# Rebalancing SBUF slots between the wide activation pool and the general tile pool

A Trainium2 kernel in Tile, reviewed for correctness before it was run.

## The reference

~~~python
import math
import jax, jax.numpy as jnp
from jax import lax
import numpy as np
D_MODEL = 1024
BATCH = 1
SEQ = 512
DEPTH = 2
POOL_WIDTH = D_MODEL // 4
FOURIER_WIDTH = D_MODEL // 4
ATTN_WIDTH = D_MODEL // 2
POOL_WINDOWS = (2, 4, 8, 16)
N_POOL_GROUPS = len(POOL_WINDOWS)
POOL_GROUP_DIM = POOL_WIDTH // N_POOL_GROUPS
N_FOURIER_GROUPS = 4
FOURIER_GROUP_DIM = FOURIER_WIDTH // N_FOURIER_GROUPS
ATTN_HEADS = 4
ATTN_HEAD_DIM = ATTN_WIDTH // (2 * ATTN_HEADS)
ATTN_V_DIM = 2 * ATTN_HEAD_DIM
Q_BLOCK = 128
D_FF = 2816
IN_COLS = POOL_WIDTH + FOURIER_WIDTH + 3 * ATTN_WIDTH
NORM_EPS = 1e-6
kernel_name = "hybrid_pool_fourier_diffattn_macaron_encoder"
def alibi_slopes(n_heads):
    return jnp.array([2.0 ** (-8.0 * (i + 1) / n_heads) for i in range(n_heads)], dtype=jnp.float32)
def lambda_init_fn(layer_idx):
    return 0.8 - 0.6 * math.exp(-0.3 * layer_idx)
def rmsnorm(x, g):
    xf = x.astype(jnp.float32)
    y = xf * lax.rsqrt(jnp.mean(xf * xf, axis=-1, keepdims=True) + NORM_EPS)
    return (y * g.astype(jnp.float32)).astype(x.dtype)
def swiglu(x, w_gate, w_up, w_down):
    return (jax.nn.silu(x @ w_gate) * (x @ w_up)) @ w_down
def pool_mixer(a, pool_w, pool_scale):
    B, S, _ = a.shape
    af = a.reshape(B, S, N_POOL_GROUPS, POOL_GROUP_DIM).astype(jnp.float32)
    prefix = jnp.concatenate(
        [jnp.zeros((B, 1, N_POOL_GROUPS, POOL_GROUP_DIM), jnp.float32), jnp.cumsum(af, axis=1)], axis=1)
    t = jnp.arange(S)
    outs = []
    for g, w in enumerate(POOL_WINDOWS):
        left = w // 2
        right = w - 1 - left
        hi = jnp.minimum(t + right + 1, S)
        lo = jnp.maximum(t - left, 0)
        pg = prefix[:, :, g]
        win_sum = jnp.take(pg, hi, axis=1) - jnp.take(pg, lo, axis=1)
        cnt = (hi - lo).astype(jnp.float32)[None, :, None]
        outs.append(win_sum / cnt - af[:, :, g])
    m = jnp.stack(outs, axis=2).astype(a.dtype)
    y = jnp.einsum('bsgc,gcd->bsgd', m, pool_w).reshape(B, S, POOL_WIDTH)
    return y * pool_scale
def fourier_mixer(f, fourier_w):
    B, S, _ = f.shape
    f4 = f.reshape(B, S, N_FOURIER_GROUPS, FOURIER_GROUP_DIM).astype(jnp.float32)
    y = jnp.real(jnp.fft.fft2(f4, axes=(1, 3), norm='ortho'))
    y = y.astype(f.dtype).reshape(B, S, FOURIER_WIDTH)
    return y @ fourier_w
def diff_attention(q, k, v, lam, lam_init, head_norm):
    B, S = q.shape[0], q.shape[1]
    n_blk = S // Q_BLOCK
    scale = ATTN_HEAD_DIM ** -0.5
    slopes = alibi_slopes(ATTN_HEADS)
    kpos = jnp.arange(S, dtype=jnp.float32)
    qb = q.reshape(B, n_blk, Q_BLOCK, ATTN_HEADS, 2, ATTN_HEAD_DIM).transpose(1, 0, 2, 3, 4, 5)
    def one_block(args):
        q_blk, i = args
        qpos = (i * Q_BLOCK + jnp.arange(Q_BLOCK)).astype(jnp.float32)
        bias = -slopes[:, None, None] * jnp.abs(qpos[:, None] - kpos[None, :])
        s = jnp.einsum('bqhjd,bkhjd->bhjqk', q_blk, k).astype(jnp.float32) * scale + bias[None, :, None]
        p = jax.nn.softmax(s, axis=-1)
        attn = p[:, :, 0] - lam.astype(jnp.float32) * p[:, :, 1]
        return jnp.einsum('bhqk,bkhe->bqhe', attn.astype(v.dtype), v)
    o = lax.map(one_block, (qb, jnp.arange(n_blk)))
    o = o.transpose(1, 0, 2, 3, 4).reshape(B, S, ATTN_HEADS, ATTN_V_DIM)
    o = rmsnorm(o, head_norm.reshape(ATTN_HEADS, ATTN_V_DIM)) * (1.0 - lam_init)
    return o.reshape(B, S, ATTN_WIDTH)
def setup_inputs(seed: int = 0) -> dict:
    key = jax.random.key(seed)
    ks = jax.random.split(key, 24)
    f32 = jnp.float32
    def nrm(k, shape, fan_in):
        return jax.random.normal(k, shape, f32) * (fan_in ** -0.5)
    def gain(k, shape):
        return 1.0 + 0.05 * jax.random.normal(k, shape, f32)
    return {
        "x": jax.random.normal(ks[0], (BATCH, SEQ, D_MODEL), f32),
        "ffn1_norm": gain(ks[1], (DEPTH, D_MODEL)),
        "ffn1_w_gate": nrm(ks[2], (DEPTH, D_MODEL, D_FF), D_MODEL),
        "ffn1_w_up": nrm(ks[3], (DEPTH, D_MODEL, D_FF), D_MODEL),
        "ffn1_w_down": nrm(ks[4], (DEPTH, D_FF, D_MODEL), D_FF),
        "mix_norm": gain(ks[5], (DEPTH, D_MODEL)),
        "w_in": nrm(ks[6], (DEPTH, D_MODEL, IN_COLS), D_MODEL),
        "pool_w": nrm(ks[7], (DEPTH, N_POOL_GROUPS, POOL_GROUP_DIM, POOL_GROUP_DIM), POOL_GROUP_DIM),
        "pool_scale": gain(ks[8], (DEPTH, POOL_WIDTH)),
        "fourier_w": nrm(ks[9], (DEPTH, FOURIER_WIDTH, FOURIER_WIDTH), FOURIER_WIDTH),
        "lam_q1": 0.1 * jax.random.normal(ks[10], (DEPTH, ATTN_HEAD_DIM), f32),
        "lam_k1": 0.1 * jax.random.normal(ks[11], (DEPTH, ATTN_HEAD_DIM), f32),
        "lam_q2": 0.1 * jax.random.normal(ks[12], (DEPTH, ATTN_HEAD_DIM), f32),
        "lam_k2": 0.1 * jax.random.normal(ks[13], (DEPTH, ATTN_HEAD_DIM), f32),
        "attn_head_norm": gain(ks[14], (DEPTH, ATTN_WIDTH)),
        "w_out": nrm(ks[15], (DEPTH, D_MODEL, D_MODEL), D_MODEL),
        "ffn2_norm": gain(ks[16], (DEPTH, D_MODEL)),
        "ffn2_w_gate": nrm(ks[17], (DEPTH, D_MODEL, D_FF), D_MODEL),
        "ffn2_w_up": nrm(ks[18], (DEPTH, D_MODEL, D_FF), D_MODEL),
        "ffn2_w_down": nrm(ks[19], (DEPTH, D_FF, D_MODEL), D_FF),
        "final_norm": gain(ks[20], (D_MODEL,)),
    }
def reference(x, ffn1_norm, ffn1_w_gate, ffn1_w_up, ffn1_w_down, mix_norm, w_in, pool_w, pool_scale,
              fourier_w, lam_q1, lam_k1, lam_q2, lam_k2, attn_head_norm, w_out,
              ffn2_norm, ffn2_w_gate, ffn2_w_up, ffn2_w_down, final_norm):
    B, S, _ = x.shape
    c0 = POOL_WIDTH
    c1 = c0 + FOURIER_WIDTH
    c2 = c1 + ATTN_WIDTH
    c3 = c2 + ATTN_WIDTH
    for l in range(DEPTH):
        h = rmsnorm(x, ffn1_norm[l])
        x = x + 0.5 * swiglu(h, ffn1_w_gate[l], ffn1_w_up[l], ffn1_w_down[l])
        h = rmsnorm(x, mix_norm[l])
        p = h @ w_in[l]
        a = p[..., :c0]
        f = p[..., c0:c1]
        q = p[..., c1:c2].reshape(B, S, ATTN_HEADS, 2, ATTN_HEAD_DIM)
        k = p[..., c2:c3].reshape(B, S, ATTN_HEADS, 2, ATTN_HEAD_DIM)
        v = p[..., c3:].reshape(B, S, ATTN_HEADS, ATTN_V_DIM)
        lam_init = lambda_init_fn(l)
        lam = (jnp.exp(jnp.sum(lam_q1[l].astype(jnp.float32) * lam_k1[l].astype(jnp.float32)))
               - jnp.exp(jnp.sum(lam_q2[l].astype(jnp.float32) * lam_k2[l].astype(jnp.float32)))
               + lam_init)
        y_pool = pool_mixer(a, pool_w[l], pool_scale[l])
        y_four = fourier_mixer(f, fourier_w[l])
        y_attn = diff_attention(q, k, v, lam, lam_init, attn_head_norm[l]).astype(x.dtype)
        y = jnp.concatenate([y_pool, y_four, y_attn], axis=-1) @ w_out[l]
        x = x + y
        h = rmsnorm(x, ffn2_norm[l])
        x = x + 0.5 * swiglu(h, ffn2_w_gate[l], ffn2_w_up[l], ffn2_w_down[l])
    return rmsnorm(x, final_norm)
_drawn_inputs = setup_inputs
def setup_inputs(seed=0):
    import zlib
    import numpy as np
    out = dict(_drawn_inputs(seed))
    spreads = {}
    factors = {'lam_k1': 2.683}
    for name, (base, spread) in spreads.items():
        noise = np.random.default_rng([zlib.crc32(name.encode()), seed]).standard_normal(out[name].shape)
        drawn = base * np.exp(spread * noise) if base else spread * noise
        out[name] = __import__('jax').numpy.asarray(drawn.astype(out[name].dtype))
    for name, factor in factors.items():
        out[name] = (out[name] * factor).astype(out[name].dtype)
    return out
~~~

## The kernel before

This version deadlocked:

~~~text
DeadlockException: Deadlock detected!
Tile hi119_4904 (needed by I-4906, InstActivation from kernel.py::71) is waiting for a slot of tag 'hi' of pool 'whi' (bufs=4); all of that tag's slots are held by hi115_4564, hi116_4724, hi117_4730, hi118_4898.
Tile g_520_4787 (needed by I-4791, InstTensorTensor from kernel.py::72) is waiting for a slot of tag 'g' of pool 'gen' (bufs=54); all of that tag's slots are held by cs_424_4400, g_494_4656, g_495_4657, g_517_4784, g_518_4785, g_519_4786, kh_503_4684, kh_506_4693, kl_504_4685, kl_507_4694, qs_502_4683, qs_505_4692, tab_435_4426, tab_436_4427, tab_437_4428, tab_438_4429, tab_439_4430, th_482_4623, th_485_4632, th_488_4641, th_491_4650, tl_483_4624, tl_486_4633, tl_489_4642, tl_492_4651, vh_427_4410, vh_429_4414, vh_431_4418, vh_433_4422, vl_428_4411, vl_430_4415, vl_432_4419, vl_434_4423, xh_25 [cut]
Tile pad_547_4875 (needed by I-4876, InstMemset from kernel.py::501) is waiting for a slot of tag 't' of pool 'act' (bufs=3); all of that tag's slots are held by pad_543_4858, win_545_4863, win_546_4865.
Tile st94_5206 (needed by I-5207, InstDMACopy from kernel.py::118) is waiting for a slot of tag 'st' of pool 'stage' (bufs=8); all of that tag's slots are held by st86_4562, st87_4722, st88_4728, st89_4896, st90_4902, st91_5101, st92_5107, st93_5200.
[cut]
~~~

~~~python
import math
import numpy as np
import concourse.bass as bass
from concourse import mybir
from concourse.masks import make_identity
F32 = mybir.dt.float32
F32R = mybir.dt.float32r
I32 = mybir.dt.int32
AF = mybir.ActivationFunctionType
ALU = mybir.AluOpType
PSUM = bass.MemoryType.PSUM
ADD, SUB, MUL, MAX = ALU.add, ALU.subtract, ALU.mult, ALU.max
P = 128
D = 1024
S = 512
L = 2
DFF = 2816
NF = DFF // P
KT = D // P
NK = KT // 2
NPAIR = NF // 2
CHUNKS = ((0, 4), (4, 8), (8, 11))
TH = S // 2
AHEAD = 3
RAWS = 5
NH = 4
EPS = 1e-6
POOL_WINDOWS = (2, 4, 8, 16)
SLOPES = [2.0 ** (-8.0 * (h + 1) / NH) for h in range(NH)]
NT = S // 2 + 2
NG = 54
NWARM = 5
ORDER = (
    "P0 N L P1 E1 P2 E0 S01 S11 S13 E2 V0 S03 S00 S10 S12 S22 S02 S21 T0 V1 GD VE TD T1 X0 S23 S20 Y0 P3 "
    "T2 PD X1 E3 Y1 A GH S30 S32 AE0 AE1 F PL0 X2 S31 S33 PL1 FE0 T3 W0a FE1 Y2 FG0 W1a FG1 TB X3 FD1 FD0 "
    "Y3 W0b W1b W2 W3"
).split()
C_FFN1, C_MIX, C_FFN2, C_FIN = 0, 16, 32, 48
C_PS, C_HN, C_IC, NSMALL = 56, 60, 68, 100
ON_VECTOR = set("AE0 AE1 FE0 FE1 M0 M1 M2 M3 P1 P2 R3 S01 S02 S21 S31 S33 V1 W3 X0 X3 Y2 Y3".split())
ON_SCALAR = set("S01 S03 S10 S11 S12 S20 S30 S32 S33".split())
def build(tc, xt, gu, dn, qk, wv, wfa, wo, pw, fw, small, lamv, alibi, dft_c, dft_s, out):
    nc = tc.nc
    V, A, G, T = nc.vector, nc.scalar, nc.gpsimd, nc.tensor
    with (
        tc.tile_pool(name="const", bufs=1) as cp,
        tc.tile_pool(name="stage", bufs=8) as stp,
        tc.tile_pool(name="whi", bufs=4) as whp,
        tc.tile_pool(name="wlo", bufs=4) as wlp,
        tc.tile_pool(name="act", bufs=3) as atp,
        tc.tile_pool(name="gen", bufs=NG) as gp,
        tc.tile_pool(name="col", bufs=1) as colp,
        tc.tile_pool(name="psum", bufs=8, space=PSUM) as pp,
    ):
        cnt = [0]
        def g(dt=F32, w=S, name="g"):
            cnt[0] += 1
            return gp.tile([P, w], dt, tag="g", name=f"{name}_{cnt[0]}")
        def col(w, name, bufs):
            cnt[0] += 1
            return colp.tile([P, w], F32, tag=name, bufs=bufs, name=f"{name}_{cnt[0]}")
        def bank(name):
            cnt[0] += 1
            return pp.tile([P, S], F32, tag="b", name=f"{name}_{cnt[0]}")
        def wide(name):
            cnt[0] += 1
            return atp.tile([P, 1024], F32, tag="t", name=f"{name}_{cnt[0]}")
        def f(t):
            return t.bitcast(F32)
        def split(src, hi, lo, lo_eng=None):
            A.activation(hi, src, AF.Copy)
            (lo_eng or V).tensor_tensor(lo, src, f(hi), SUB)
        def mm3(o, lh, ll, rh, rl, start, stop):
            T.matmul(o, lh, rh, start=start, stop=False)
            T.matmul(o, lh, rl, start=False, stop=False)
            T.matmul(o, ll, rh, start=False, stop=stop)
        raws, recipes = [], []
        def raw(src, w=1024, plus=None):
            raws.append((src, w, plus))
            return len(raws) - 1
        def operand_of(t, w=1024, eng=V, then=None):
            recipes.append((t, w, eng, then))
        for l in range(L):
            for n in range(2):
                i = 2 * l + n
                if n:
                    src = {f"P{h}": qk[l, h] for h in range(NH)}
                    src |= {"V0": wv[l, 0], "V1": wv[l, 1], "A": wfa[l, 1], "F": wfa[l, 0]}
                    src |= {"W0a": wo[l, 0], "W1a": wo[l, 1], "W2": wo[l, 2], "W3": wo[l, 3]}
                    for x in ORDER:
                        if x in src:
                            for z in range(2):
                                operand_of(raw(src[x][:, z * 1024 : (z + 1) * 1024]), eng=V if x in ON_VECTOR else G)
                for c0, c1 in CHUNKS:
                    tail = []
                    for u in range(c0, c1):
                        a11, a21, a22, a12 = [gu[i, u][:, q * 1024 : (q + 1) * 1024] for q in range(4)]
                        if raws:
                            t, t11 = raw(a21, plus=a22), raw(a11)
                        else:
                            t11, t = raw(a11), raw(a21, plus=a22)
                        t12, t22 = raw(a12), raw(a22)
                        head = [(t, a11), (t11, a21)]
                        for x, then in (head if recipes else head[::-1]) + tail + [(t, a12), (t11, None), (t12, None)]:
                            operand_of(x, then=then)
                        tail = [(t22, None), (t, None)]
                    for x, then in tail:
                        operand_of(x, then=then)
                    for m in range(KT):
                        w = 2 * (c1 - c0) * P
                        operand_of(raw(dn[i, m][:, 2 * c0 * P : 2 * c1 * P], w), w)
        tiles, ready = {}, {}
        pos = [0, 0, 0]
        def load(upto):
            while pos[1] < min(len(raws), upto):
                src, w, plus = raws[pos[1]]
                st = stp.tile([P, 1024], F32, tag="st", name=f"st{pos[1]}")
                nc.sync.dma_start(st[:, 0:w], src)
                if plus is not None:
                    G.dma_start(st[:, 0:w], plus, accum_op=ADD)
                tiles[pos[1]] = st
                pos[1] += 1
        def produce(i, parts=1):
            src, w, eng, then = recipes[i]
            load(src + RAWS)
            t = tiles[src]
            hi = whp.tile([P, 1024], F32R, tag="hi", name=f"hi{i}")
            lo = wlp.tile([P, 1024], F32R, tag="lo", name=f"lo{i}")
            q = w // parts
            for j in range(parts):
                s = slice(j * q, (j + 1) * q)
                split(t[:, s], hi[:, s], lo[:, s], eng)
            if then is not None:
                G.dma_start(t[:, 0:w], then, accum_op=ADD)
            ready[i] = hi, lo
        def operand():
            i = pos[0]
            pos[0] += 1
            while pos[2] < min(len(recipes), i + AHEAD + 1):
                produce(pos[2])
                pos[2] += 1
            return ready.pop(i)
        def weights():
            return (*operand(), *operand())
        sm = cp.tile([P, NSMALL], F32, name="sm")
        nc.sync.dma_start(sm, small)
        X = [cp.tile([P, S], F32, name=f"x{k}") for k in range(KT)]
        for k in range(KT):
            nc.sync.dma_start(X[k], xt[k])
            if k % 2:
                load(min(k // 2 + 1, 2 + (k > 6)))
        al = cp.tile([P, 896], F32, name="al")
        ident = cp.tile([P, P], F32, name="ident")
        make_identity(nc, ident)
        ones = cp.tile([P, P], F32R, name="ones")
        onef = cp.tile([P, P], F32, name="onef")
        V.memset(onef, 1.0)
        V.tensor_copy(ones, onef)
        warm = g(w=1, name="warm")
        A.activation(warm, onef[:, 0:1], AF.Silu)
        idle0, idle = g(), g(F32R)
        V.memset(idle0, 0.0)
        V.tensor_copy(idle, idle0)
        wb = bank("idle")
        for n in range(NWARM):
            T.matmul(wb, ones, idle, start=n == 0, stop=n == NWARM - 1)
        zf = [cp.tile([P, P], F32, name=f"zf{i}") for i in range(2)]
        for z in zf:
            G.memset(z, 0.0)
        C5 = 1.5 ** 0.2
        D0 = C5 ** (1.0 / 3.0)
        GUESS = 519526879.0 + round(math.log2(D0) * 2.0 ** 23)
        def rsqrt(ss, n, act):
            v = g(name="v")
            if act:
                A.activation(v, ss, AF.Copy, bias=-0.5 * EPS, scale=-0.5 / n)
            else:
                V.tensor_scalar(v, ss, -0.5 / n, -0.5 * EPS, MUL, ADD)
            return rsqrt_of(v, act)
        def rsqrt_of(v, act, w=S):
            y = g(w=w, name="y")
            t = g(w=w, name="t")
            def square():
                if act:
                    A.activation(t, y, AF.Square)
                else:
                    V.tensor_tensor(t, y, y, MUL)
            V.tensor_scalar(y.bitcast(I32), v.bitcast(I32), -0.5, GUESS, MUL, ADD)
            square()
            V.tensor_tensor(t, t, v, MUL)
            V.scalar_tensor_tensor(y, t, 1.5 * D0 * D0, y, ADD, MUL)
            square()
            V.tensor_tensor(t, t, v, MUL)
            V.scalar_tensor_tensor(t, t, 2.5 / C5**3, t, ADD, MUL)
            V.scalar_tensor_tensor(y, t, 1.875 / C5, y, ADD, MUL)
            return y
        def total(hi, lo):
            b = bank("ss")
            T.matmul(b, ones, hi, start=True, stop=False)
            T.matmul(b, ones, lo, start=False, stop=True)
            return b
        class Norm:
            def __init__(self, c):
                self.c, self.h, self.l, self.acc, self.r = c, {}, {}, None, None
            def feed(self, k):
                self.scaled(k)
                self.squared(k)
            def scaled(self, k):
                gain = sm[:, self.c + k : self.c + k + 1]
                self.h[k], self.l[k] = g(F32R, name="xh"), g(F32R, name="xl")
                V.tensor_scalar(self.h[k], X[k], gain, None, MUL)
                V.scalar_tensor_tensor(self.l[k], X[k], gain, f(self.h[k]), MUL, SUB)
            def squared(self, k):
                sq = g(name="sq")
                A.activation(sq, X[k], AF.Square)
                if self.acc is None:
                    self.acc = sq
                else:
                    (V if k == KT - 1 else G).tensor_tensor(self.acc, self.acc, sq, ADD)
            def end(self):
                if self.r is None:
                    hi, lo = g(F32R), g(F32R)
                    split(self.acc, hi, lo)
                    self.r = rsqrt(total(hi, lo), D, False)
        class PairNorm(Norm):
            def __init__(self, c):
                super().__init__(c)
                self.b, self.x = {}, {}
            def scaled(self, k):
                gain = sm[:, self.c + k : self.c + k + 1]
                self.b[k] = g(name="xg")
                A.activation(self.b[k], X[k], AF.Copy, scale=gain)
                if k % 2 == 0:
                    return
                b1, b2 = self.b.pop(k - 1), self.b.pop(k)
                c0, c1 = slice(0, TH), slice(TH, S)
                ta, tb = g(name="ta"), g(name="tb")
                V.tensor_tensor(ta[:, c0], b1[:, c0], b1[:, c1], SUB)
                V.tensor_tensor(ta[:, c1], b1[:, c1], b2[:, c1], SUB)
                V.tensor_tensor(tb[:, c0], ta[:, c1], b1[:, c0], SUB)
                V.tensor_tensor(tb[:, c1], b2[:, c0], tb[:, c0], ADD)
                one = g(F32R, name="xo")
                split(b1[:, c0], one[:, c0], one[:, c1])
                res = {1: (one[:, c0], one[:, c1])}
                for src, js in ((ta, (5, 7)), (tb, (6, 4)), (b2, (2, 3))):
                    hi, lo = g(F32R, name="xh"), g(F32R, name="xl")
                    split(src, hi, lo)
                    for j, c in zip(js, (c0, c1)):
                        res[j] = hi[:, c], lo[:, c]
                self.x[k // 2] = res
        class Final:
            def __init__(self):
                self.acc, self.xg = None, {}
                self.one = g(w=2, name="one")
                V.memset(self.one, 1.0)
            def feed(self, k):
                sq = g(name="sq")
                A.activation(sq, X[k], AF.Square)
                gain = sm[:, C_FIN + k : C_FIN + k + 1]
                self.xg[k] = g(name="xg")
                A.activation(self.xg[k], X[k], AF.Copy, scale=gain)
                if self.acc is None:
                    self.acc = sq
                elif k < KT - 1:
                    G.tensor_tensor(self.acc, self.acc, sq, ADD)
                else:
                    self.last = sq
            def columns(self, sq):
                b = bank("ss")
                for i in range(4):
                    T.matmul(b[:, i : i + 1], sq[:, i * P : (i + 1) * P], self.one[:, 0:1], start=True, stop=True)
                return b[:, 0:4]
            def finish(self):
                v = g(w=4, name="v")
                V.tensor_scalar(v, self.columns(self.acc), -0.5 / D, -0.5 * EPS, MUL, ADD)
                V.scalar_tensor_tensor(v, self.columns(self.last), -0.5 / D, v, MUL, ADD)
                y = rsqrt_of(v, False, 4)
                r = bank("r")
                dg = g(name="dg")
                for i in range(4):
                    s = slice(i * P, (i + 1) * P)
                    V.tensor_scalar(dg[:, s], ident, y[:, i : i + 1], None, MUL)
                    T.matmul(r[:, s], onef, dg[:, s], start=True, stop=True)
                for k in range(KT):
                    t = g(name="out")
                    V.tensor_tensor(t, r, self.xg[k], MUL)
                    (nc.sync if k % 2 else nc.scalar).dma_start(out[k], t)
        def pair(b, w, rh, rl, ks=range(KT), steps=((0, 4), (4, 7), (7, 8))):
            w0h, w0l, w1h, w1l = w
            order = [(k, z) for q in steps for z in range(2) for k in range(*q) if k in ks]
            for k, z in order:
                wh, wl = (w0h, w0l) if k < 4 else (w1h, w1l)
                s = slice((2 * (k % 4) + z) * P, (2 * (k % 4) + z + 1) * P)
                mm3(b[z], wh[:, s], wl[:, s], rh[k], rl[k], k == 0, k == KT - 1)
        def halves(x):
            return x.rearrange("p (z n) -> p z n", z=2)
        class Unit:
            def __init__(self, nm):
                self.nm = nm
            def product(self, q, j, start, stop):
                wh, wl = operand()
                k = {"skip_group_check": True}
                for p in range(NK):
                    xh, xl = self.nm.x[p][j]
                    for z in range(2):
                        s = slice((2 * p + z) * P, (2 * p + z + 1) * P)
                        o = q[:, z * TH : (z + 1) * TH]
                        T.matmul(o, wh[:, s], xh, start=start and p == 0 and z == 0, stop=False, **k)
                        T.matmul(o, wl[:, s], xh, start=False, stop=False, **k)
                        T.matmul(o, wh[:, s], xl, start=False, stop=stop and p == NK - 1 and z == 1, **k)
            def head(self, swapped=False):
                self.qe, self.qa = bank("qe"), bank("qa")
                for q, j in ((self.qa, 1), (self.qe, 5)) if swapped else ((self.qe, 5), (self.qa, 1)):
                    self.product(q, j, True, True)
                self.q1 = g(name="q1")
                A.activation(self.q1, self.qa, AF.Copy)
            def middle(self):
                self.qb, self.qg = bank("qb"), bank("qg")
                self.product(self.qb, 6, True, True)
                self.product(self.qg, 7, True, True)
                self.y, self.v, self.w22 = g(name="y"), g(name="v"), g(name="w22")
                V.tensor_tensor(self.y, self.qb, self.q1, ADD)
                V.tensor_tensor(self.v, self.qe, self.y, ADD)
                V.tensor_tensor(self.w22, self.qg, self.v, SUB)
                self.product(self.qa, 2, False, True)
                self.nm.end()
                r = self.nm.r
                self.r = [r[:, i * TH : (i + 1) * TH].unsqueeze(1).to_broadcast([P, 2, TH]) for i in range(2)]
                self.t = [halves(wide("t")) for _ in range(2)]
                V.tensor_tensor(self.t[0][:, :, 0:TH], halves(self.qa), self.r[0], MUL)
                V.tensor_tensor(self.t[1][:, :, TH:S], halves(self.w22), self.r[1], MUL)
            def tail(self):
                self.product(self.qg, 4, False, True)
                w21, w12 = g(name="w21"), g(name="w12")
                V.tensor_tensor(w21, self.qg, self.y, SUB)
                V.tensor_tensor(self.t[1][:, :, 0:TH], halves(w21), self.r[0], MUL)
                a1 = self.hidden(self.t[1])
                self.product(self.qe, 3, False, True)
                V.tensor_tensor(w12, self.qe, self.y, ADD)
                V.tensor_tensor(self.t[0][:, :, TH:S], halves(w12), self.r[1], MUL)
                return [self.hidden(self.t[0]), a1]
            def hidden(self, t):
                A.activation(t[:, 0], t[:, 0], AF.Silu)
                V.tensor_tensor(t[:, 0], t[:, 0], t[:, 1], MUL)
                h, lo = g(F32R, name="ah"), g(F32R, name="al")
                split(t[:, 0], h, lo)
                return h, lo
        def ffn(nm, nxt, first=False):
            for c0, c1 in CHUNKS:
                act, last = [], None
                for u in range(c0, c1):
                    unit = Unit(nm)
                    unit.head(first and u == 0)
                    if first and u == 0:
                        for k in range(KT):
                            nm.squared(k)
                    if last:
                        act += last.tail()
                    unit.middle()
                    last = unit
                act += last.tail()
                n = 2 * (c1 - c0)
                for m in range(KT):
                    wh, wl = operand()
                    b = bank("dn")
                    for j in range(n):
                        s = slice(j * P, (j + 1) * P)
                        mm3(b, wh[:, s], wl[:, s], *act[j], j == 0, j == n - 1)
                    V.scalar_tensor_tensor(X[m], b, 0.5, X[m], MUL, ADD)
                    if c1 == NPAIR:
                        nxt.feed(m)
        def mixer(l, nm, nxt):
            lam0 = 0.8 - 0.6 * math.exp(-0.3 * l)
            yh, yl = {}, {}
            Y_POOL, Y_HEAD, Y_FOUR = (0, 1), (2, 3, 4, 7), (5, 6)
            def emit_y(i, src, eng=None):
                yh[i], yl[i] = g(F32R, name="yh"), g(F32R, name="yl")
                split(src, yh[i], yl[i], eng)
            def proj():
                w = weights()
                b = [bank("pp0"), bank("pp1")]
                pair(b, w, nm.h, nm.l)
                return b
            def qk_parts(h, b):
                tq, tk = g(name="tq"), g(name="tk")
                V.scalar_tensor_tensor(tq, b[0], 0.125 / SLOPES[h], nm.r, MUL, MUL)
                V.tensor_tensor(tk, b[1], nm.r, MUL)
                res = []
                for j in range(2):
                    a, o = slice(64 * j, 64 * j + 64), slice(64 - 64 * j, 128 - 64 * j)
                    qs, kh, kl = g(F32R, name="qs"), g(F32R, name="kh"), g(F32R, name="kl")
                    A.activation(qs[a], tq[a], AF.Copy)
                    A.activation(kh[a], tk[a], AF.Copy)
                    V.tensor_tensor(qs[o], tq[a], f(qs)[a], SUB)
                    V.tensor_tensor(kl[a], tk[a], f(kh)[a], SUB)
                    A.activation(kh[o], tk[a], AF.Copy)
                    A.activation(kl[o], f(kl)[a], AF.Copy)
                    res.append((qs, kh, kl))
                return res
            def scores(h, qt, res):
                u = 384 - P * qt
                mx, nb, rs, rc = col(2, "mx", 4), col(2, "nb", 4), col(2, "rs", 4), col(3, "rc", 4)
                sc = []
                for j in range(2):
                    qs, kh, kl = res[j]
                    b = bank(f"S{h}")
                    T.matmul(b, qs[:, qt * P : (qt + 1) * P], kh, start=True, stop=False)
                    T.matmul(b, qs[:, qt * P : (qt + 1) * P], kl, start=False, stop=True)
                    t = g(name="sc")
                    V.tensor_tensor_reduce(
                        out=t, in0=b, in1=al[:, u : u + S], scale=1.0, scalar=-3.0e38,
                        op0=ADD, op1=MAX, accum_out=mx[:, j : j + 1],
                    )
                    (V if f"M{h}" in ON_VECTOR else G).tensor_scalar(nb[:, j : j + 1], mx[:, j : j + 1], -SLOPES[h], None, MUL)
                    A.activation(t, t, AF.Exp, bias=nb[:, j : j + 1], scale=SLOPES[h], accum_out=rs[:, j : j + 1])
                    sc.append(t)
                V.reciprocal(rc[:, 0:2], rs)
                V.tensor_scalar(rc[:, 2:3], rc[:, 1:2], lm["neg"], None, MUL)
                if f"S{h}{qt}" in ON_SCALAR:
                    A.activation(sc[0], sc[0], AF.Copy, scale=rc[:, 0:1])
                elif f"S{h}{qt}" in ON_VECTOR:
                    V.tensor_scalar(sc[0], sc[0], rc[:, 0:1], None, MUL)
                else:
                    G.tensor_scalar(sc[0], sc[0], rc[:, 0:1], 1.0, MUL, MUL)
                V.scalar_tensor_tensor(sc[0], sc[1], rc[:, 2:3], sc[0], MUL, ADD)
                return sc[0]
            def transposed(h, attn):
                th, tl = [], []
                for kt in range(4):
                    b = bank(f"T{h}")
                    for qt in range(4):
                        T.transpose(b[:, qt * P : (qt + 1) * P], attn[qt][:, kt * P : (kt + 1) * P], ident)
                    hi, lo = g(F32R, name="th"), g(F32R, name="tl")
                    split(b, hi, lo)
                    th.append(hi)
                    tl.append(lo)
                return th, tl
            def weighted(h, tr):
                th, tl = tr
                o = bank(f"AV{h}")
                s = slice(h * P, (h + 1) * P)
                for kt in range(4):
                    mm3(o, vh[kt][:, s], vl[kt][:, s], th[kt], tl[kt], kt == 0, kt == 3)
                sq, hi, lo = g(name="osq"), g(F32R, name="osh"), g(F32R, name="osl")
                A.activation(sq, o, AF.Square)
                split(sq, hi, lo, V if f"X{h}" in ON_VECTOR else G)
                return o, hi, lo
            def head_out(h, o, hi, lo):
                r = rsqrt(total(hi, lo), P, f"R{h}" not in ON_VECTOR)
                t = g(name="yo")
                V.scalar_tensor_tensor(t, o, lm["hn"][:, h : h + 1], r, MUL, MUL)
                emit_y(Y_HEAD[h], t, V if f"Y{h}" in ON_VECTOR else G)
            bk, qkp, attn, tr, av = {}, {}, {h: {} for h in range(NH)}, {}, {}
            lm, vh, vl, pm, four = {}, [], [], {}, {}
            def do_lam():
                lv = g(w=256, name="lv")
                nc.scalar.dma_start(lv, lamv[l])
                lp = g(w=64, name="lp")
                le = col(4, "le", 2)
                for j in range(2):
                    V.tensor_tensor(lp, lv[:, j * 128 : j * 128 + 64], lv[:, j * 128 + 64 : j * 128 + 128], MUL)
                    V.tensor_reduce(le[:, j : j + 1], lp, mybir.AxisListType.X, ADD)
                A.activation(le[:, 0:2], le[:, 0:2], AF.Exp)
                V.tensor_tensor(le[:, 2:3], le[:, 1:2], le[:, 0:1], SUB)
                V.tensor_scalar(le[:, 3:4], le[:, 2:3], -lam0, None, ADD)
                lm["neg"] = le[:, 3:4]
                lm["hn"] = col(4, "hn", 2)
                V.tensor_scalar(lm["hn"], sm[:, C_HN + 4 * l : C_HN + 4 * l + 4], 1.0 - lam0, None, MUL)
            def do_values(c):
                if c == 0:
                    bk["v"] = [bank("v") for _ in range(4)]
                w = weights()
                for kk in range(4):
                    wh, wl = w[2 * (kk // 2)], w[2 * (kk // 2) + 1]
                    s = slice((kk % 2) * S, (kk % 2 + 1) * S)
                    k = 4 * c + kk
                    for tt in range(4):
                        ts = slice(tt * P, (tt + 1) * P)
                        mm3(bk["v"][tt], nm.h[k][:, ts], nm.l[k][:, ts], wh[:, s], wl[:, s], k == 0, k == KT - 1)
            def do_values_out():
                rb = bank("rb")
                for i in range(4):
                    T.transpose(rb[:, i * P : (i + 1) * P], nm.r[:, i * P : (i + 1) * P], ident)
                rcol = col(4, "rcol", 2)
                V.tensor_copy(rcol, rb[:, 0:S:P])
                for tt in range(4):
                    hi, lo = g(F32R, name="vh"), g(F32R, name="vl")
                    A.activation(hi, bk["v"][tt], AF.Copy, scale=rcol[:, tt : tt + 1])
                    V.scalar_tensor_tensor(lo, bk["v"][tt], rcol[:, tt : tt + 1], f(hi), MUL, SUB)
                    vh.append(hi)
                    vl.append(lo)
            def do_pool_loads():
                pwt = g(w=256, name="pw")
                nc.scalar.dma_start(pwt, pw[l])
                four["pw"] = g(F32R, w=256), g(F32R, w=256)
                split(pwt, *four["pw"])
            def do_windows(i):
                e_ = V if f"AE{i}" in ON_VECTOR else G
                W = S + 16
                a = wide("pad")
                G.memset(a[:, 0:8], 0.0)
                G.memset(a[:, S + 8 : W], 0.0)
                V.tensor_tensor(a[:, 8 : S + 8], bk["A"][i], nm.r, MUL)
                m = g(name="m")
                sums, cur = [], a
                for n in range(2 if i == 0 else 4):
                    lo_, hi_ = ((1, 0), (1, 1), (2, 2), (4, 4))[n]
                    nw = wide("win")
                    c0, c1 = ((1, W), (2, W - 1), (4, W - 3), (8, W - 8))[n]
                    e_.tensor_tensor(nw[:, c0:c1], cur[:, c0 - lo_ : c1 - lo_], cur[:, c0 + hi_ : c1 + hi_], ADD)
                    sums.append(nw)
                    cur = nw
                for n, rows in ((-2, slice(0, 64)), (-1, slice(64, 128))):
                    w = sums[n][rows, 8 : S + 8]
                    V.scalar_tensor_tensor(
                        m[rows], w, 1.0 / POOL_WINDOWS[2 * i + 2 + n], a[rows, 8 : S + 8], MUL, SUB)
                    for n, c in enumerate((slice(0, 8), slice(S - 8, S))):
                        ic = sm[rows, C_IC + 16 * i + 8 * n : C_IC + 16 * i + 8 * n + 8]
                        V.tensor_tensor(m[rows, c], w[:, c], ic, MUL)
                for c in (slice(0, 8), slice(S - 8, S)):
                    V.tensor_tensor(m[:, c], m[:, c], a[:, c.start + 8 : c.stop + 8], SUB)
                pm[i] = m
            def do_pool(i):
                pwh, pwl = four["pw"]
                mh, ml = g(F32R), g(F32R)
                split(pm[i], mh, ml)
                o = bank("PL")
                s = slice(i * P, (i + 1) * P)
                mm3(o, pwh[:, s], pwl[:, s], mh, ml, True, True)
                t = g(name="yp")
                c = C_PS + 2 * l + i
                V.tensor_scalar(t, o, sm[:, c : c + 1], None, MUL)
                emit_y(Y_POOL[i], t)
            def do_fold(i):
                ft, e = g(name="ft"), g(name="e")
                V.tensor_tensor(ft, bk["F"][i], nm.r, MUL)
                (V if f"FE{i}" in ON_VECTOR else G).tensor_tensor(e[:, 1:256], ft[:, 1:256], ft[:, 511:256:-1], ADD)
                V.tensor_tensor(e[:, 257:512], ft[:, 1:256], ft[:, 511:256:-1], SUB)
                V.tensor_copy(e[:, 0:1], ft[:, 0:1])
                V.memset(e[:, 256:257], 0.0)
                V.tensor_copy(zf[i][:, 0:1], ft[:, 256:257])
                eh, el = g(F32R, name="eh"), g(F32R, name="el")
                split(e, eh, el)
                zh, zl = g(F32R, w=P, name="zh"), g(F32R, w=P, name="zl")
                split(zf[i], zh, zl)
                four["e", i] = (eh, el)
                four["z", i] = (zh, zl)
            def do_map_loads():
                four["raw"] = g(name="fw"), g(w=256, name="cs")
                nc.scalar.dma_start(four["raw"][0], fw[l])
                nc.scalar.dma_start(four["raw"][1], dft_c)
            def do_channel_maps():
                fwt, cs = four["raw"]
                fwh, fwl, ch, cl = g(F32R), g(F32R), g(F32R, w=256), g(F32R, w=256)
                split(fwt, fwh, fwl)
                split(cs, ch, cl)
                four["gm"] = []
                for z in range(2):
                    b = bank("GH")
                    zs = slice(z * P, (z + 1) * P)
                    for i in range(2):
                        s = slice(i * 256, (i + 1) * 256)
                        mm3(b[:, s], ch[:, zs], cl[:, zs], fwh[:, s], fwl[:, s], True, True)
                    hi, lo = g(F32R), g(F32R)
                    split(b, hi, lo)
                    four["gm"].append((hi, lo))
            def do_table_loads():
                four["rt"] = [g(w=NT, name="tab") for _ in range(5)]
                for j, t in enumerate(four["rt"]):
                    nc.scalar.dma_start(t, dft_s[:, j * NT : (j + 1) * NT])
            def do_tables():
                four["tab"] = []
                for t in four["rt"]:
                    hi, lo = g(F32R, w=NT), g(F32R, w=NT)
                    split(t, hi, lo)
                    four["tab"].append((hi, lo))
            def do_channels(st):
                b = bank("FG")
                for z in range(2):
                    part = []
                    for i in range(2):
                        s = slice(z * 256 + st * P, z * 256 + (st + 1) * P)
                        eh, el = four["e", i]
                        part.append((eh[:, s], el[:, s], z, i))
                    if z and st == 0:
                        part += [(*four["z", i], 0, i) for i in range(2)]
                    for n, (lh, ll, zz, i) in enumerate(part):
                        s = slice(i * 256, (i + 1) * 256)
                        gh, gl = four["gm"][zz]
                        mm3(b[:, z * 256 : (z + 1) * 256], lh, ll, gh[:, s], gl[:, s], n == 0, n == len(part) - 1)
                hi, lo = g(F32R), g(F32R)
                split(b, hi, lo)
                four["fg", st] = (hi, lo)
            def do_positions(ct):
                fg, tabs = [four["fg", 0], four["fg", 1]], four["tab"]
                bp, bq = bank("FP"), bank("FQ")
                for z, b in ((0, bp), (1, bq)):
                    s = slice(z * 256 + ct * P, z * 256 + (ct + 1) * P)
                    for st in range(2):
                        rh, rl = tabs[2 * z + st]
                        mm3(b[:, 0:NT], fg[st][0][:, s], fg[st][1][:, s], rh, rl, st == 0, z == 1 and st == 1)
                s = slice(256 + ct * P, 256 + (ct + 1) * P)
                T.matmul(bp[:, 0:NT], fg[0][0][:, s], tabs[4][0], start=False, stop=False)
                T.matmul(bp[:, 0:NT], fg[0][1][:, s], tabs[4][0], start=False, stop=True)
                pf, t = g(w=NT, name="pf"), g(name="yf")
                A.activation(pf, bp[:, 0:NT], AF.Copy)
                V.tensor_tensor(t[:, 0:257], pf[:, 0:257], bq[:, 0:257], ADD)
                V.tensor_tensor(t[:, 511:256:-1], pf[:, 1:256], bq[:, 1:256], SUB)
                emit_y(Y_FOUR[ct], t)
            def do_out(c, ks=range(KT)):
                if ("w", c) not in bk:
                    bk["w", c] = weights()
                    bk["o", c] = [bank("wo0"), bank("wo1")]
                pair(bk["o", c], bk["w", c], yh, yl, ks)
                if ks[-1] < KT - 1:
                    return
                for z in range(2):
                    m = 2 * c + z
                    V.tensor_tensor(X[m], X[m], bk["o", c][z], ADD)
                    nxt.feed(m)
            steps = {
                "N": nm.end, "L": do_lam, "V0": lambda: do_values(0), "V1": lambda: do_values(1), "VE": do_values_out,
                "PD": do_pool_loads, "GD": do_map_loads, "GH": do_channel_maps, "TD": do_table_loads, "TB": do_tables,
                "W0a": lambda: do_out(0, range(4)), "W1a": lambda: do_out(1, range(4)),
                "W0b": lambda: do_out(0, range(4, KT)), "W1b": lambda: do_out(1, range(4, KT)),
                "W2": lambda: do_out(2), "W3": lambda: do_out(3),
            }
            for n in ("P0", "P1", "P2", "P3", "A", "F"):
                steps[n] = lambda n=n: bk.__setitem__(n, proj())
            for n, fn in (("AE", do_windows), ("PL", do_pool), ("FE", do_fold), ("FG", do_channels), ("FD", do_positions)):
                for i in range(2):
                    steps[f"{n}{i}"] = lambda fn=fn, i=i: fn(i)
            for h in range(NH):
                steps[f"E{h}"] = lambda h=h: qkp.__setitem__(h, qk_parts(h, bk[f"P{h}"]))
                for qt in range(4):
                    steps[f"S{h}{qt}"] = lambda h=h, qt=qt: attn[h].__setitem__(qt, scores(h, qt, qkp[h]))
                steps[f"T{h}"] = lambda h=h: tr.__setitem__(h, transposed(h, attn[h]))
                steps[f"X{h}"] = lambda h=h: av.__setitem__(h, weighted(h, tr[h]))
                steps[f"Y{h}"] = lambda h=h: head_out(h, *av[h])
            for n in ORDER:
                steps[n]()
        nm = PairNorm(C_FFN1)
        produce(0, NK)
        pos[2] = 1
        for k in range(KT):
            nm.scaled(k)
        for l in range(L):
            nx = Norm(C_MIX + 8 * l)
            ffn(nm, nx, l == 0)
            if l == 0:
                nc.sync.dma_start(al, alibi)
            nm, nx = nx, PairNorm(C_FFN2 + 8 * l)
            mixer(l, nm, nx)
            nm, nx = nx, PairNorm(C_FFN1 + 8 * (l + 1)) if l + 1 < L else Final()
            ffn(nm, nx)
            nm = nx
        nm.finish()
def _tables():
    p, u = np.arange(P)[:, None], np.arange(896)[None, :]
    alibi = -np.abs(p - u + 384).astype(np.float32)
    inv = np.zeros((2, P, S), np.float32)
    t = np.arange(S)
    for gidx, w in enumerate(POOL_WINDOWS):
        left = w // 2
        c = np.minimum(t + w - left, S) - np.maximum(t - left, 0)
        inv[gidx // 2, 64 * (gidx % 2) : 64 * (gidx % 2) + 64] = (1.0 / c).astype(np.float32)
    norm = 1.0 / math.sqrt(S * 64)
    e = np.outer(np.arange(64), np.arange(64)) % 64
    ang = 2.0 * np.pi * e / 64
    dc = np.zeros((P, 2, P))
    for i in range(2):
        q = slice(64 * i, 64 * i + 64)
        dc[q, 0, q] = np.cos(ang) * norm
        dc[q, 1, q] = -np.sin(ang) * norm
    ts = np.outer(np.arange(S // 2), np.arange(NT)) % S
    cs, sn = np.cos(2 * np.pi * ts / S), np.sin(2 * np.pi * ts / S)
    cs[(4 * ts) % S == 0] = np.round(cs[(4 * ts) % S == 0])
    sn[(4 * ts) % S == 0] = np.round(sn[(4 * ts) % S == 0])
    alt = np.zeros((P, NT))
    alt[0] = (-1.0) ** np.arange(NT)
    ds = np.concatenate([cs[:P], cs[P:], sn[:P], sn[P:], alt], axis=1)
    return alibi, inv, dc.reshape(P, 2 * P).astype(np.float32), ds.astype(np.float32)
def _pack(inputs):
    a = {k: np.asarray(v) for k, v in inputs.items()}
    c = np.ascontiguousarray
    res = {"xt": c(a["x"][0].T).reshape(KT, P, S)}
    gu = np.empty((2 * L, NPAIR, P, 4, NK, 2, P), np.float32)
    dn = np.empty((2 * L, KT, P, NF, P), np.float32)
    for l in range(L):
        for n in range(2):
            i = 2 * l + n
            for z, nm in enumerate(("gate", "up")):
                w = a[f"ffn{n + 1}_w_{nm}"][l].reshape(NK, 2, P, NPAIR, 2, P)
                for q, (row, c_) in enumerate(((0, 0), (1, 0), (1, 1), (0, 1))):
                    gu[i, :, :, q, :, z] = w[:, c_, :, :, row].transpose(2, 1, 0, 3)
            w = a[f"ffn{n + 1}_w_down"][l].reshape(NF, P, KT, P)
            dn[i] = w.transpose(2, 1, 0, 3)
    res["gu"] = gu.reshape(2 * L, NPAIR, P, 4096)
    res["dn"] = dn.reshape(2 * L, KT, P, NF * P)
    win = a["w_in"].reshape(L, KT, P, 2048)
    q = win[..., 512:1024].reshape(L, KT, P, NH, P)
    k = win[..., 1024:1536].reshape(L, KT, P, NH, P)
    res["qk"] = c(np.stack([q, k], axis=4).transpose(0, 3, 2, 1, 4, 5)).reshape(L, NH, P, 2048)
    res["wv"] = c(win[..., 1536:].reshape(L, 2, 4, P, 512).transpose(0, 1, 3, 2, 4)).reshape(L, 2, P, 2048)
    fa = np.stack([win[..., 256:512], win[..., 0:256]], axis=1)
    res["wfa"] = c(fa.transpose(0, 1, 3, 2, 4)).reshape(L, 2, P, 2048)
    wo = a["w_out"].reshape(L, KT, P, 4, 2, P)[:, [0, 1, 4, 5, 6, 2, 3, 7]]
    res["wo"] = c(wo.transpose(0, 3, 2, 1, 4, 5)).reshape(L, 4, P, 2048)
    pw = np.zeros((L, P, 2, P), np.float32)
    for gidx in range(4):
        q = slice(64 * (gidx % 2), 64 * (gidx % 2) + 64)
        pw[:, q, gidx // 2, q] = a["pool_w"][:, gidx]
    res["pw"] = pw.reshape(L, P, 2 * P)
    res["fw"] = c(a["fourier_w"].reshape(L, 2, P, 256).transpose(0, 2, 1, 3)).reshape(L, P, 512)
    sm = np.empty((P, NSMALL), np.float32)
    for nm, o in (("ffn1_norm", C_FFN1), ("mix_norm", C_MIX), ("ffn2_norm", C_FFN2)):
        sm[:, o : o + 16] = a[nm].reshape(2 * KT, P).T
    sm[:, C_FIN : C_FIN + 8] = a["final_norm"].reshape(KT, P).T
    sm[:, C_PS : C_PS + 4] = a["pool_scale"].reshape(4, P).T
    sm[:, C_HN : C_HN + 8] = a["attn_head_norm"].reshape(8, P).T
    lam = np.concatenate([a[f"lam_{n}"] for n in ("q1", "k1", "q2", "k2")], axis=1)
    res["lamv"] = c(np.broadcast_to(lam[:, None], (L, P, 256)))
    res["alibi"], inv, res["dft_c"], res["dft_s"] = _tables()
    for i in range(2):
        sm[:, C_IC + 16 * i : C_IC + 16 * i + 8] = inv[i][:, :8]
        sm[:, C_IC + 16 * i + 8 : C_IC + 16 * i + 16] = inv[i][:, S - 8 :]
    res["small"] = sm
    return res
def kernel(**inputs):
    import concourse.bacc as _bacc
    import concourse.tile as _tile
    from concourse.bass_utils import run_bass_kernel_spmd as _run
    nc = _bacc.Bacc("TRN2", target_bir_lowering=False, num_devices=1)
    arrays, args = {}, {}
    for name, a in _pack(inputs).items():
        arrays[f"in_{name}"] = a
        args[name] = nc.dram_tensor(f"in_{name}", a.shape, F32, kind="ExternalInput").ap()
    args["out"] = nc.dram_tensor("out_t", (KT, P, S), F32, kind="ExternalOutput").ap()
    with _tile.TileContext(nc) as tc:
        build(tc, **args)
    r = _run(nc, [arrays], core_ids=[0])
    return np.ascontiguousarray(r.results[0]["out_t"].reshape(D, S).T).reshape(1, S, D)
~~~

## The change

The earlier version deadlocked over tile slots in the mixer, with the pad tile of the second pooling window among the waiters. This version gives the wide `act` pool a fourth 4 KiB slot, so the pad of `AE1` can be written while the pad and two window sums of `AE0` are live. That frees the second bank of `A` and lets `F` proceed. Two 2 KiB slots are taken from `gen`, so the SBUF footprint stays the same.

~~~diff
--- before.py
+++ after.py
@@ -27,9 +27,9 @@
 EPS = 1e-6
 POOL_WINDOWS = (2, 4, 8, 16)
 SLOPES = [2.0 ** (-8.0 * (h + 1) / NH) for h in range(NH)]
 NT = S // 2 + 2
-NG = 54
+NG = 52
 NWARM = 5
 ORDER = (
     "P0 N L P1 E1 P2 E0 S01 S11 S13 E2 V0 S03 S00 S10 S12 S22 S02 S21 T0 V1 GD VE TD T1 X0 S23 S20 Y0 P3 "
     "T2 PD X1 E3 Y1 A GH S30 S32 AE0 AE1 F PL0 X2 S31 S33 PL1 FE0 T3 W0a FE1 Y2 FG0 W1a FG1 TB X3 FD1 FD0 "
@@ -46,9 +46,9 @@
         tc.tile_pool(name="const", bufs=1) as cp,
         tc.tile_pool(name="stage", bufs=8) as stp,
         tc.tile_pool(name="whi", bufs=4) as whp,
         tc.tile_pool(name="wlo", bufs=4) as wlp,
-        tc.tile_pool(name="act", bufs=3) as atp,
+        tc.tile_pool(name="act", bufs=4) as atp,
         tc.tile_pool(name="gen", bufs=NG) as gp,
         tc.tile_pool(name="col", bufs=1) as colp,
         tc.tile_pool(name="psum", bufs=8, space=PSUM) as pp,
     ):
~~~

## The check

The check is the build for the chip, then a run in the instruction-level simulator with its race detector on. The run must end, and the outputs must be finite and agree with the reference within bounds. The ways it can end:

A. it passes
B. a data race: two accesses to the same memory (SBUF, PSUM or DRAM) that nothing orders, a PSUM bank conflict among them
C. a semaphore race: a wait that different increments can meet, or an increment or clear that is not ordered with a wait and can change what the wait sees
D. deadlock or hang: instructions wait on each other for ever, whether the build finds the cycle, the simulator stops, or the run times out
E. NaN or inf turns up in an output or on the way
F. wrong values: finite, but they differ from the reference by more than the check allows
G. a read of memory that was never written or still holds another tile's data, or an access out of bounds
H. the build refuses the kernel: no space, an operand or instruction that the hardware rules do not allow, or a check of the builder such as low-precision accumulation
I. the chip stops the program with an error

## The review, before the run

Only two slot counts change: `NG = 54` becomes 52 and `act` goes from 3 to 4. Arithmetic, layouts, DMA sources, PSUM flags and engine choices are untouched, so slot liveness is the first risk.

**SBUF space.** One more `act` tile costs 1024 × 4 = 4096 B per partition, and two fewer `gen` tiles save 2 × 2048 B. The total is about 207 KiB: stage 32, whi 16, wlo 16, act 16, gen 104, constants about 22.4, columns under 1. That fits the roughly 208 KiB the Trainium skill's SBUF page calls usable. Safe.

**What the fourth `act` slot buys.** In the old deadlock, `pad_547` waited on `pad_543`, `win_545` and `win_546`. The likely bank count at that point is 516 (A1), 521 and 524 (GH), 531, 533, 539 and 541 (scores), which leaves one bank for the two that `F` needs. A fourth slot lets `V.tensor_tensor(a[:, 8 : S + 8], bk["A"][i], nm.r, MUL)` drain 516. `F` then finishes and its 16 `xh`/`xl` tiles are released. With 54 gen slots this could work. It requires the program to reach that point.

**gen slots, counted.** The old report lists 33 holders before its cut. The remaining 21 match 8 `xh`, 8 `xl`, `nm.r`, and the `yh`/`yl` pairs of `Y0` and `Y1`, which makes exactly 54. So 51 tiles besides `g_517`, `g_518` and `g_519` were pinned.

Now go back to `Y1`, with 52 slots. Live gen tiles once `E3` has dropped `tq`/`tk` and `total` has consumed `osh`/`osl`:
- `fw_423` and `cs_424`: 2, read only by `GH`
- `g_494`, `g_495` (pool weights): 2, read by `PL0`/`PL1`
- `qs`, `kh`, `kl` of head 3: 6, read by `S30`..`S33`
- `tab`: 5, read by `TB`
- `th`/`tl` of `T2`: 8, read by `X2`
- `vh`/`vl`: 8, read by `X2` and `X3`
- `xh`/`xl`: 16, read by `A` and then `F`
- `nm.r`: 1, read through `FE1`
- `yh`/`yl` of `Y0`: 2, read by the output projection

That is 50. `head_out(1)` calls `rsqrt`, which needs `v`, `y` and `t` live together: `v = g(name="v")`, then `y = g(w=w, name="y")` and `t = g(w=w, name="t")`. `v` and `y` take slots 51 and 52. The first write of `t_511`, `A.activation(t, y, AF.Square)`, needs a 53rd. `v` and `y` are both read after it, so neither can go.

**Can any of the 50 leave first?**
- `fw` and `cs` need `fwh_517` to `cl_520`, which come later in the same tag.
- The head 3 operands need all four score steps, whose `sc` tiles are later gen tiles.
- `th`/`tl`, `vh`/`vl` and `xh`/`xl` need banks for `X2`, `X3` and `F`. These follow the `GH` bank in PSUM tag order, and its first matmul reads `ch` and `fwh`.
- The pool weights, `tab`, `nm.r` and `yh`/`yl` have still later readers.

None can be released, so the wait closes on itself.

**Second check at GH.** Even if `Y1` got through, 51 pinned tiles plus `fw_423` make 52, so `fwh_517` has no slot. With 54 slots, `fwh` and `fwl` fitted and `fw` was then freed. Here the PSUM order stops at bank 521, so `F` never gets its banks and the extra `act` slot is never the deciding resource.

**Other places.**
- `E3` peaks at 44 + 8 = 52, which just fits.
- `stage`, `whi` and `wlo` counts are unchanged; the `whi` and `stage` waits in the old report follow from the stalled matmuls.
- Races, semaphores, uninitialised reads and numerics: no changed code, and Tile orders the conflicting accesses that it sees.

The place that deserves the least trust is `NG = 52` against the `Y1` and `GH` steps of `ORDER`. The failure should appear at build time.

A 2%, B 0.5%, C 0.5%, D 94%, E 0.5%, F 1%, G 0.5%, H 0.9%, I 0.1%.

Forecast: D.

## The result

The version deadlocked.

~~~text
DeadlockException: Deadlock detected!
Tile t_511_4707 (needed by I-4709, InstActivation from kernel.py::185) is waiting for a slot of tag 'g' of pool 'gen' (bufs=52); all of that tag's slots are held by cs_424_4400, fw_423_4399, g_494_4656, g_495_4657, kh_503_4684, kh_506_4693, kl_504_4685, kl_507_4694, qs_502_4683, qs_505_4692, tab_435_4426, tab_436_4427, tab_437_4428, tab_438_4429, tab_439_4430, th_482_4623, th_485_4632, th_488_4641, th_491_4650, tl_483_4624, tl_486_4633, tl_489_4642, tl_492_4651, v_509_4704, vh_427_4410, vh_429_4414, vh_431_4418, vh_433_4422, vl_428_4411, vl_430_4415, vl_432_4419, vl_434_4423, xh_256_3497, xh_2 [cut]
Tile hi119_4904 (needed by I-4906, InstActivation from kernel.py::71) is waiting for a slot of tag 'hi' of pool 'whi' (bufs=4); all of that tag's slots are held by hi115_4564, hi116_4724, hi117_4730, hi118_4898.
Tile win_549_4880 (needed by I-4881, InstTensorTensor from kernel.py::510) is waiting for a slot of tag 't' of pool 'act' (bufs=4); all of that tag's slots are held by pad_543_4858, pad_547_4875, win_545_4863, win_546_4865.
Tile st94_5206 (needed by I-5207, InstDMACopy from kernel.py::118) is waiting for a slot of tag 'st' of pool 'stage' (bufs=8); all of that tag's slots are held by st86_4562, st87_4722, st88_4728, st89_4896, st90_4902, st91_5101, st92_5107, st93_5200.
If the tiles on a line above must be live at the same time, raise bufs= for their tag or give some of them another tag.
  line 739, in kernel: with _tile.TileContext(nc) as tc:
~~~

## The repair

A later version passed the same check. Against the failing version:

~~~diff
--- before.py
+++ after.py
@@ -28,7 +28,7 @@
 POOL_WINDOWS = (2, 4, 8, 16)
 SLOPES = [2.0 ** (-8.0 * (h + 1) / NH) for h in range(NH)]
 NT = S // 2 + 2
-NG = 52
+NG = 54
 NWARM = 5
 ORDER = (
     "P0 N L P1 E1 P2 E0 S01 S11 S13 E2 V0 S03 S00 S10 S12 S22 S02 S21 T0 V1 GD VE TD T1 X0 S23 S20 Y0 P3 "
@@ -44,7 +44,7 @@
     V, A, G, T = nc.vector, nc.scalar, nc.gpsimd, nc.tensor
     with (
         tc.tile_pool(name="const", bufs=1) as cp,
-        tc.tile_pool(name="stage", bufs=8) as stp,
+        tc.tile_pool(name="stage", bufs=7) as stp,
         tc.tile_pool(name="whi", bufs=4) as whp,
         tc.tile_pool(name="wlo", bufs=4) as wlp,
         tc.tile_pool(name="act", bufs=4) as atp,
~~~

## Which parts matter

Each of these was run through the same check:

- only the part of the repair at lines 31 to 31 (from `NG = 52`) of the failing version: was refused by the build ("ValueError: Not enough space for pool "gen" with 108 kb per partition, max_allocated=0 in MemoryType.SB. There was 105.4375 kb per partition left /   Pool allocated at kernel.py:51 /   line 740, in kernel: build(tc, **args)")
- only the part of the repair at lines 47 to 47 (from `tc.tile_pool(name="stage", bufs=8) as stp,`) of the failing version: deadlocked, as before

## Why

The fault is `NG = 52`. The mixer needs more general tiles live at `Y1` than that, and none of them can leave.

**Where the waiter stands.** The code numbers place `t_511` in `head_out(1)`. The `E3` step ends at `kl_507`, the bank in `total` is 508, then come `v_509`, `y_510` and `t_511`. The waiting instruction is the `InstActivation` of `A.activation(t, y, AF.Square)`.

**The count.** Tiles written earlier in code order and read later:
- `fw_423`, `cs_424`: 2, read at `GH`.
- `g_494`, `g_495`: 2, read by `PL0` and `PL1`.
- `qs`, `kh`, `kl` of head 3: 6, read by `S30` to `S33`.
- `tab`: 5, read by `TB`.
- `th`/`tl` of `T2`: 8, read by `X2`.
- `vh`/`vl`: 8, read by `X2` and `X3`.
- `xh`/`xl`: 16, read until `F`.
- `nm.r`: 1, and the `yh`/`yl` pair of `Y0`: 2.

That is 50. `v_509` and `y_510` make 52, so `t_511` is the 53rd. The printed holders fit this list as far as they go; the rest is cut.

**Why nothing leaves.** Every later tile of tag `g` queues behind `t_511`. `GH` needs `fwh_517` and `ch_519` before it can first write bank 521. `F` takes its banks after that one in tag order, so `F` cannot run and the 16 `xh`/`xl` tiles stay. `X2` comes after `F`.

**The other lines of the message are consequences.** The first FFN uses 11 × 7 + 3 × 8 = 101 operands. The projections up to `A` take 101 to 114, `F` takes 115 and 116, and `W0` takes 117 and 118. So `hi119` of `W1` waits for `F` to release `hi115`, and `st94` waits further up the same load chain. `win_549` in `AE1` waits on `pad_543`, `win_545` and `win_546` of `AE0`. Their last readers write `m_544`, which queues behind `t_511`.

**Why the fourth `act` slot did not help.** With 54 slots, `Y1` passes and leaves 52 pinned. `fwh` and `fwl` make 54, `fw` leaves and `ch` enters. That is where the older version stopped, at `g_520`. By then bank 521 can be written. With `pad_547` in a fourth `act` slot, the second bank of `A` drains, `F` gets both banks and the `xh`/`xl` slots return. At 52 the program never gets that far.

**The repair.** `NG = 54` removes the shortage. `bufs=7` for `stage` frees 4 KiB to pay for it. The runs decide:
- `NG` alone was refused, needing 108 kb with 105.4375 kb left.
- `stage` alone still deadlocked.
- Together they passed. This is a cure: the tiles now have their slots.

The fourth `act` slot, unchanged by the repair, is also part of the working set, since 54 with three `act` slots deadlocked. With 8 `stage` and 4 `act` slots, 52 was the most that fits, because 53 needs 106 kb and 105.4375 kb was left.

**Not settled.** By the count, 53 would stop at `fwl_518` (not run). Taking the space from a pool other than `stage` and `act` is not run, and the time cost of seven stage slots is not shown.

## On a chip

Nothing reaches a chip. The exception is raised at `with _tile.TileContext(nc) as tc:` while the kernel is being built, so no program exists to run. This rests on the tool message; how a hand-synchronised form with 52 slots would behave is not shown.

## The review in hindsight

The review chose D and named the exact waiter, `t_511`. The deciding step was listing the tiles live at `Y1` with the reader of each, arriving at 50, and then adding the three that `rsqrt` holds together: "The first write of `t_511`, `A.activation(t, y, AF.Square)`, needs a 53rd."

It then asked of each group whether it could leave first, and closed the loop through the `GH` bank and `F`. It also used the older report properly: it reconstructed that run's 54 holders and saw that the bottleneck there was reached only after `Y1` and part of `GH`. So the added `act` slot could matter at 54 but not at 52. The later runs agree. One small gap: the `E3` peak of 52 leaves out `osh_498` and `osl_499` of `X1`, so it assumes that `total` has already read them; the printed holders up to `kl_507` show that `E3` did get through.

## What to carry to other kernels

When slots move from one pool to another to cure a deadlock, recount the live tiles of the pool that shrinks at every step up to the old stall, including short-lived scratch such as `v`, `y` and `t`. An older report that shows a pool full is a reason to count whether its holders could have left: `gen` had no slots to give here, while `stage` was reported full as well and could give one. Check the byte budget together with the slot counts: here, by the count, the working set needed 54 `gen` and 4 `act` slots, and the passing version took the space from `stage`.
